# Merging hi and lo moving operands into full-bank matmuls for two of the seven block products in the fast FFN up projection

A Trainium2 kernel in raw Bass, reviewed for correctness before it was run.

## The reference

~~~python
import math
import jax, jax.numpy as jnp
from jax import lax
import numpy as np
D_MODEL = 1024
BATCH = 1
SEQ = 512
DEPTH = 2
CHUNK = 64
Q_BLOCK = 128
EPS = 1e-6
D_PLE = 256
D_FF = 2816
A_HEADS = 8
A_KV_HEADS = 2
A_HEAD_DIM = 64
A_WINDOW = 128
A_WINDOW_CHUNKS = A_WINDOW // CHUNK
S5_CH = 256
S5_GROUP = 16
S5_GROUPS = S5_CH // S5_GROUP
S5_STATE = 64
C_HEADS = 8
C_HEAD_DIM = 64
C_Q_RANK = 256
C_KV_RANK = 128
IDX_HEADS = 4
IDX_DIM = 64
TOPK_MAX = 256
D_HEADS = 4
D_HEAD_DIM = 64
EV_WIDTHS = (A_HEADS * A_HEAD_DIM, A_KV_HEADS * A_HEAD_DIM, A_KV_HEADS * A_HEAD_DIM, S5_CH)
EV_IN = A_HEADS * A_HEAD_DIM + 2 * A_KV_HEADS * A_HEAD_DIM + S5_CH
EV_OUT = A_HEADS * A_HEAD_DIM + S5_CH
OD_WIDTHS = (C_Q_RANK, C_KV_RANK, IDX_DIM, IDX_HEADS,
             2 * D_HEADS * D_HEAD_DIM, 2 * D_HEADS * D_HEAD_DIM, 2 * D_HEADS * D_HEAD_DIM)
OD_IN = C_Q_RANK + C_KV_RANK + IDX_DIM + IDX_HEADS + 6 * D_HEADS * D_HEAD_DIM
OD_OUT = C_HEADS * C_HEAD_DIM + 2 * D_HEADS * D_HEAD_DIM
kernel_name = 'hybrid_streaming_encoder'
def rms_norm(x, g):
    xf = x.astype(jnp.float32)
    y = xf * lax.rsqrt(jnp.mean(xf * xf, axis=-1, keepdims=True) + EPS)
    return (y * g.astype(jnp.float32)).astype(x.dtype)
def swiglu(h, w_gate, w_up, w_down):
    return (jax.nn.silu(h @ w_gate) * (h @ w_up)) @ w_down
def split_cols(z, widths):
    out, start = [], 0
    for w in widths:
        out.append(z[..., start:start + w])
        start += w
    return out
def to_blocks(a):
    b, t = a.shape[:2]
    return jnp.moveaxis(a.reshape(b, t // Q_BLOCK, Q_BLOCK, *a.shape[2:]), 1, 0)
def from_blocks(a):
    nb, b, qb = a.shape[:3]
    return jnp.moveaxis(a, 0, 1).reshape(b, nb * qb, *a.shape[3:])
def sliding_window_sink_attention(q, k, v, sinks):
    b, t = q.shape[:2]
    nc = t // CHUNK
    g = A_HEADS // A_KV_HEADS
    qc = q.reshape(b, nc, CHUNK, A_KV_HEADS, g, A_HEAD_DIM)
    kc = k.reshape(b, nc, CHUNK, A_KV_HEADS, A_HEAD_DIM)
    vc = v.reshape(b, nc, CHUNK, A_KV_HEADS, A_HEAD_DIM)
    def band(a):
        parts = [jnp.pad(a, ((0, 0), (j, 0), (0, 0), (0, 0), (0, 0)))[:, :nc]
                 for j in range(A_WINDOW_CHUNKS - 1, -1, -1)]
        return jnp.concatenate(parts, axis=2)
    kb, vb = band(kc), band(vc)
    s = jnp.einsum('bnqkgd,bnskd->bnkgqs', qc, kb).astype(jnp.float32) * (A_HEAD_DIM ** -0.5)
    src_chunk = (jnp.arange(nc)[:, None] - (A_WINDOW_CHUNKS - 1)
                 + jnp.arange(A_WINDOW_CHUNKS * CHUNK)[None, :] // CHUNK)
    valid = (src_chunk >= 0)[None, :, None, None, None, :]
    s = jnp.where(valid, s, -jnp.inf)
    sink = sinks.astype(jnp.float32).reshape(1, 1, A_KV_HEADS, g, 1, 1)
    m = jnp.maximum(jnp.max(s, axis=-1, keepdims=True), sink)
    e = jnp.exp(s - m)
    pr = e / (jnp.sum(e, axis=-1, keepdims=True) + jnp.exp(sink - m))
    o = jnp.einsum('bnkgqs,bnskd->bnqkgd', pr.astype(v.dtype), vb)
    return o.reshape(b, t, A_HEADS * A_HEAD_DIM)
def _complex_linear_combine(earlier, later):
    a1r, a1i, b1r, b1i = earlier
    a2r, a2i, b2r, b2i = later
    return (a1r * a2r - a1i * a2i, a1r * a2i + a1i * a2r,
            a2r * b1r - a2i * b1i + b2r, a2r * b1i + a2i * b1r + b2i)
def s5_mixer(u, lam_re, lam_im, log_dt, b_re, b_im, c_re, c_im, d_skip, w_glu):
    f32 = jnp.float32
    bsz, t = u.shape[:2]
    uf = u.astype(f32).reshape(bsz, t, S5_GROUPS, S5_GROUP)
    lr, li = lam_re.astype(f32), lam_im.astype(f32)
    dt = jnp.exp(log_dt.astype(f32))[:, None]
    mag = jnp.exp(lr * dt)
    ar, ai = mag * jnp.cos(li * dt), mag * jnp.sin(li * dt)
    den = lr * lr + li * li
    zr = ((ar - 1.0) * lr + ai * li) / den
    zi = (ai * lr - (ar - 1.0) * li) / den
    br, bi = b_re.astype(f32), b_im.astype(f32)
    bbr = zr[..., None] * br - zi[..., None] * bi
    bbi = zr[..., None] * bi + zi[..., None] * br
    xr = jnp.einsum('btgp,gnp->btgn', uf, bbr)
    xi = jnp.einsum('btgp,gnp->btgn', uf, bbi)
    shape = (1, t, S5_GROUPS, S5_STATE)
    elems = (jnp.broadcast_to(ar, shape), jnp.broadcast_to(ai, shape), xr, xi)
    _, _, sr, si = lax.associative_scan(_complex_linear_combine, elems, axis=1)
    y = (jnp.einsum('btgn,gpn->btgp', sr, c_re.astype(f32))
         - jnp.einsum('btgn,gpn->btgp', si, c_im.astype(f32))
         + d_skip.astype(f32) * uf)
    y = jax.nn.gelu(y.reshape(bsz, t, S5_CH))
    y = y * jax.nn.sigmoid(y @ w_glu.astype(f32))
    return y.astype(u.dtype)
def dsa_mixer(c_q, c_kv, k_idx, w_idx, q_norm, kv_norm, w_uq, w_uk, w_uv, w_qidx):
    f32 = jnp.float32
    b, t = c_q.shape[:2]
    topk = min(TOPK_MAX, t // 4)
    cq = rms_norm(c_q, q_norm)
    ckv = rms_norm(c_kv, kv_norm)
    q = (cq @ w_uq).reshape(b, t, C_HEADS, C_HEAD_DIM)
    q_lat = jnp.einsum('bthd,rhd->bthr', q, w_uk)
    q_idx = (cq @ w_qidx).reshape(b, t, IDX_HEADS, IDX_DIM)
    w_h = w_idx * (IDX_HEADS ** -0.5)
    key_pos = jnp.arange(t)
    def block(args):
        qi, ql, wh, blk = args
        pos = blk * Q_BLOCK + jnp.arange(Q_BLOCK)
        limit = (pos // CHUNK + 1) * CHUNK
        visible = key_pos[None, :] < limit[:, None]
        score = jnp.einsum('bqhd,bsd->bqhs', qi, k_idx).astype(f32) * (IDX_DIM ** -0.5)
        score = jnp.einsum('bqhs,bqh->bqs', jax.nn.relu(score), wh.astype(f32))
        score = jnp.where(visible[None], score, -jnp.inf)
        _, idx = lax.top_k(score, topk)
        sel_ok = idx < limit[None, :, None]
        c_sel = jax.vmap(lambda c, i: c[i])(ckv, idx)
        s = jnp.einsum('bqhr,bqkr->bqhk', ql, c_sel).astype(f32) * (C_HEAD_DIM ** -0.5)
        s = jnp.where(sel_ok[:, :, None, :], s, -jnp.inf)
        pr = jax.nn.softmax(s, axis=-1).astype(c_sel.dtype)
        ctx = jnp.einsum('bqhk,bqkr->bqhr', pr, c_sel)
        return jnp.einsum('bqhr,rhd->bqhd', ctx, w_uv)
    nb = t // Q_BLOCK
    out = lax.map(block, (to_blocks(q_idx), to_blocks(q_lat), to_blocks(w_h), jnp.arange(nb)))
    return from_blocks(out).reshape(b, t, C_HEADS * C_HEAD_DIM)
def diff_attention(q, k, v, lam_q1, lam_k1, lam_q2, lam_k2, head_norm, lam_init):
    f32 = jnp.float32
    b, t = q.shape[:2]
    lam = (jnp.exp(jnp.sum(lam_q1.astype(f32) * lam_k1.astype(f32)))
           - jnp.exp(jnp.sum(lam_q2.astype(f32) * lam_k2.astype(f32))) + lam_init)
    key_pos = jnp.arange(t)
    def block(args):
        qb, blk = args
        pos = blk * Q_BLOCK + jnp.arange(Q_BLOCK)
        visible = key_pos[None, :] < ((pos // CHUNK + 1) * CHUNK)[:, None]
        s = jnp.einsum('bqhjd,bshjd->bhjqs', qb, k).astype(f32) * (D_HEAD_DIM ** -0.5)
        a = jax.nn.softmax(jnp.where(visible, s, -jnp.inf), axis=-1)
        attn = a[:, :, 0] - lam * a[:, :, 1]
        return jnp.einsum('bhqs,bshe->bqhe', attn.astype(v.dtype), v)
    nb = t // Q_BLOCK
    o = from_blocks(lax.map(block, (to_blocks(q), jnp.arange(nb))))
    o = rms_norm(o, head_norm) * (1.0 - lam_init)
    return o.reshape(b, t, D_HEADS * 2 * D_HEAD_DIM)
def setup_inputs(seed: int = 0) -> dict:
    key = jax.random.key(seed)
    ks = iter(jax.random.split(key, 40))
    n_ev = (DEPTH + 1) // 2
    n_od = DEPTH // 2
    G, N, P = S5_GROUPS, S5_STATE, S5_GROUP
    def nrm(shape, scale):
        return jax.random.normal(next(ks), shape, jnp.float32) * scale
    def gain(shape):
        return 1.0 + nrm(shape, 0.02)
    x = nrm((BATCH, SEQ, D_MODEL), 1.0)
    p = nrm((DEPTH, BATCH, SEQ, D_PLE), 1.0)
    norms = gain((DEPTH, 4, D_MODEL))
    ffn_w_gate = nrm((DEPTH, 2, D_MODEL, D_FF), D_MODEL ** -0.5)
    ffn_w_up = nrm((DEPTH, 2, D_MODEL, D_FF), D_MODEL ** -0.5)
    ffn_w_down = nrm((DEPTH, 2, D_FF, D_MODEL), D_FF ** -0.5)
    ple_w_gate = nrm((DEPTH, D_MODEL, D_MODEL), D_MODEL ** -0.5)
    ple_w_proj = nrm((DEPTH, D_PLE, D_MODEL), D_PLE ** -0.5)
    ev_w_in = nrm((n_ev, D_MODEL, EV_IN), D_MODEL ** -0.5)
    ev_w_out = nrm((n_ev, EV_OUT, D_MODEL), EV_OUT ** -0.5)
    a_sinks = nrm((n_ev, A_HEADS), 0.5)
    s5_lam_re = -0.5 + nrm((n_ev, G, N), 0.01)
    s5_lam_im = (jnp.broadcast_to(math.pi * jnp.arange(N, dtype=jnp.float32), (n_ev, G, N))
                 + nrm((n_ev, G, N), 0.01))
    s5_log_dt = jax.random.uniform(next(ks), (n_ev, G), jnp.float32, math.log(1e-3), math.log(1e-1))
    s5_b_re = nrm((n_ev, G, N, P), P ** -0.5)
    s5_b_im = nrm((n_ev, G, N, P), P ** -0.5)
    s5_c_re = nrm((n_ev, G, P, N), (2 * N) ** -0.5)
    s5_c_im = nrm((n_ev, G, P, N), (2 * N) ** -0.5)
    s5_d = nrm((n_ev, G, P), 1.0)
    s5_w_glu = nrm((n_ev, S5_CH, S5_CH), S5_CH ** -0.5)
    od_w_in = nrm((n_od, D_MODEL, OD_IN), D_MODEL ** -0.5)
    od_w_out = nrm((n_od, OD_OUT, D_MODEL), OD_OUT ** -0.5)
    c_q_norm = gain((n_od, C_Q_RANK))
    c_kv_norm = gain((n_od, C_KV_RANK))
    c_w_uq = nrm((n_od, C_Q_RANK, C_HEADS * C_HEAD_DIM), C_Q_RANK ** -0.5)
    c_w_uk = nrm((n_od, C_KV_RANK, C_HEADS, C_HEAD_DIM), C_KV_RANK ** -0.5)
    c_w_uv = nrm((n_od, C_KV_RANK, C_HEADS, C_HEAD_DIM), C_KV_RANK ** -0.5)
    c_w_qidx = nrm((n_od, C_Q_RANK, IDX_HEADS * IDX_DIM), C_Q_RANK ** -0.5)
    d_lam_q1 = nrm((n_od, D_HEAD_DIM), 0.1)
    d_lam_k1 = nrm((n_od, D_HEAD_DIM), 0.1)
    d_lam_q2 = nrm((n_od, D_HEAD_DIM), 0.1)
    d_lam_k2 = nrm((n_od, D_HEAD_DIM), 0.1)
    d_head_norm = gain((n_od, 2 * D_HEAD_DIM))
    final_norm = gain((D_MODEL,))
    return {'x': x, 'p': p, 'norms': norms, 'ffn_w_gate': ffn_w_gate, 'ffn_w_up': ffn_w_up,
            'ffn_w_down': ffn_w_down, 'ple_w_gate': ple_w_gate, 'ple_w_proj': ple_w_proj,
            'ev_w_in': ev_w_in, 'ev_w_out': ev_w_out, 'a_sinks': a_sinks,
            's5_lam_re': s5_lam_re, 's5_lam_im': s5_lam_im, 's5_log_dt': s5_log_dt,
            's5_b_re': s5_b_re, 's5_b_im': s5_b_im, 's5_c_re': s5_c_re, 's5_c_im': s5_c_im,
            's5_d': s5_d, 's5_w_glu': s5_w_glu, 'od_w_in': od_w_in, 'od_w_out': od_w_out,
            'c_q_norm': c_q_norm, 'c_kv_norm': c_kv_norm, 'c_w_uq': c_w_uq, 'c_w_uk': c_w_uk,
            'c_w_uv': c_w_uv, 'c_w_qidx': c_w_qidx, 'd_lam_q1': d_lam_q1, 'd_lam_k1': d_lam_k1,
            'd_lam_q2': d_lam_q2, 'd_lam_k2': d_lam_k2, 'd_head_norm': d_head_norm,
            'final_norm': final_norm}
def reference(x, p, norms, ffn_w_gate, ffn_w_up, ffn_w_down, ple_w_gate, ple_w_proj,
              ev_w_in, ev_w_out, a_sinks, s5_lam_re, s5_lam_im, s5_log_dt, s5_b_re, s5_b_im,
              s5_c_re, s5_c_im, s5_d, s5_w_glu, od_w_in, od_w_out, c_q_norm, c_kv_norm,
              c_w_uq, c_w_uk, c_w_uv, c_w_qidx, d_lam_q1, d_lam_k1, d_lam_q2, d_lam_k2,
              d_head_norm, final_norm):
    b, t, _ = x.shape
    h = x
    for i in range(DEPTH):
        j = i // 2
        h = h + 0.5 * swiglu(rms_norm(h, norms[i, 0]), ffn_w_gate[i, 0], ffn_w_up[i, 0], ffn_w_down[i, 0])
        hn = rms_norm(h, norms[i, 1])
        if i % 2 == 0:
            zq, zk, zv, zu = split_cols(hn @ ev_w_in[j], EV_WIDTHS)
            o_a = sliding_window_sink_attention(
                zq.reshape(b, t, A_HEADS, A_HEAD_DIM),
                zk.reshape(b, t, A_KV_HEADS, A_HEAD_DIM),
                zv.reshape(b, t, A_KV_HEADS, A_HEAD_DIM), a_sinks[j])
            o_b = s5_mixer(zu, s5_lam_re[j], s5_lam_im[j], s5_log_dt[j], s5_b_re[j], s5_b_im[j],
                           s5_c_re[j], s5_c_im[j], s5_d[j], s5_w_glu[j])
            mix = jnp.concatenate([o_a, o_b], axis=-1) @ ev_w_out[j]
        else:
            cq, ckv, kidx, widx, dq, dk, dv = split_cols(hn @ od_w_in[j], OD_WIDTHS)
            o_c = dsa_mixer(cq, ckv, kidx, widx, c_q_norm[j], c_kv_norm[j], c_w_uq[j],
                            c_w_uk[j], c_w_uv[j], c_w_qidx[j])
            lam_init = 0.8 - 0.6 * math.exp(-0.3 * i)
            o_d = diff_attention(
                dq.reshape(b, t, D_HEADS, 2, D_HEAD_DIM),
                dk.reshape(b, t, D_HEADS, 2, D_HEAD_DIM),
                dv.reshape(b, t, D_HEADS, 2 * D_HEAD_DIM),
                d_lam_q1[j], d_lam_k1[j], d_lam_q2[j], d_lam_k2[j], d_head_norm[j], lam_init)
            mix = jnp.concatenate([o_c, o_d], axis=-1) @ od_w_out[j]
        h = h + mix
        h = h + 0.5 * swiglu(rms_norm(h, norms[i, 2]), ffn_w_gate[i, 1], ffn_w_up[i, 1], ffn_w_down[i, 1])
        gate = jax.nn.sigmoid(rms_norm(h, norms[i, 3]) @ ple_w_gate[i])
        h = h + gate * (p[i] @ ple_w_proj[i])
    return rms_norm(h, final_norm)
_drawn_inputs = setup_inputs
def setup_inputs(seed=0):
    import zlib
    import numpy as np
    out = dict(_drawn_inputs(seed))
    spreads = {}
    factors = {'a_sinks': 8.0,
     's5_lam_re': 8.0,
     's5_lam_im': 2.698,
     's5_log_dt': 2.872,
     's5_b_re': 3.719,
     's5_b_im': 3.673,
     's5_c_re': 3.687,
     's5_c_im': 3.732,
     'c_q_norm': 7.604,
     'c_kv_norm': 8.0,
     'd_lam_q1': 5.243,
     'd_lam_q2': 8.0,
     'd_head_norm': 8.0,
     'final_norm': 2.837}
    for name, (base, spread) in spreads.items():
        noise = np.random.default_rng([zlib.crc32(name.encode()), seed]).standard_normal(out[name].shape)
        drawn = base * np.exp(spread * noise) if base else spread * noise
        out[name] = __import__('jax').numpy.asarray(drawn.astype(out[name].dtype))
    for name, factor in factors.items():
        out[name] = (out[name] * factor).astype(out[name].dtype)
    return out
~~~

## The kernel before

This version passed the check below.

Parts that the change does not touch are left out, as marked.

~~~python
from contextlib import ExitStack
import math
import concourse.bass as bass
from concourse import mybir
F32 = mybir.dt.float32
F32R = mybir.dt.float32r
I32 = mybir.dt.int32
ACT = mybir.ActivationFunctionType
ALU = mybir.AluOpType
AX_X = mybir.AxisListType.X
MULT, ADD, SUB = ALU.mult, ALU.add, ALU.subtract
P = 128
D = 1024
T = 512
FF = 2816
KD = D // P
NF = FF // P
BLOCKS = 8
SLOTS = 4
AHEAD = 2
EPS = 1e-6
GROUP = 4
QB = 128
NQ = T // QB
CH = 64
HD = 64
SCALE = HD ** -0.5
HEADS = 8
MASKED = -1e30
LOWEST = -3e38
KEEP = 128
PLE_K = 2
LAM_INIT = 0.8 - 0.6 * math.exp(-0.3)
NORMS = 9
# ... lines 35 to 39 left out
FFN_UP, FFN_DOWN = 2 * NF, NF
PLAINS = (6, 6, 6, 6)
PLAIN_BANKS = ((0, 1), (2, 3), (5, 6), (0, 1), (2, 3), (0, 1))
SQUARED = (2, 6)
FAST_BEFORE = tuple(sum(NF - p for p in PLAINS[:f]) for f in range(4))
HALF = T // 2
KH = KD // 2
EV_IN, EV_OUT, OD_IN, OD_OUT = 8, 6, 16, 8
PLE_ORDER = ("P0", "G0", "G1", "G2", "G3", "G4", "P1", "G5", "G6", "G7")
LENGTHS = (FFN_UP + FFN_DOWN, EV_IN, EV_OUT, FFN_UP + FFN_DOWN, len(PLE_ORDER),
           FFN_UP + FFN_DOWN, OD_IN, OD_OUT, FFN_UP + FFN_DOWN, len(PLE_ORDER))
STARTS = tuple(sum(LENGTHS[:i]) for i in range(len(LENGTHS) + 1))
CHUNKS = STARTS[-1]
TWO_PI = (6.28125, 0.0019340515, 1.2556659e-06)
LN2 = (0.693359375, -2.12194440e-04)
ROUND = 1.5 * 2.0 ** 23
IDX = 4
CHOOSING = tuple(m for m in range(NQ) if (m + 1) * QB > KEEP)
ROUNDS = KEEP // 8
OD_IN_ORDER = (0, 1, 2, 3) + tuple(4 * kind + i for i in range(4) for kind in (1, 2, 3))
OD_OUT_ORDER = ((0, 2), (0, 3), (1, 2), (1, 3), (0, 0), (0, 1), (1, 0), (1, 1))
D_UNITS = 4 * NQ
UNITS = D_UNITS + NQ * HEADS // 2
GROUPS = UNITS + 3
Z_GROUPS = 12
C_PREP = tuple([(kind, i) for i in range(4) for kind in ("q", "k")] + [("v", i) for i in range(4)])
C_PREP_AT = {12: (0, 1), 13: (2, 3), 14: (4, 5), 15: (6, 7), 16: (8,), 18: (9,), 20: (10,), 22: (11,)}
D_TURNS = {24: (0, 1), 26: (2, 3)}
C_HIGH = {23: 0, 27: 1, 31: 2}
D_TILES = {29: 0, 30: 1, 31: 2, 32: 3, 33: 4}
LAST_TILES = (5, 6, 7)
SELECTS = {4: 1, 6: 1, 7: 5, 8: 5, 9: 4, 10: 4, 11: 4, 12: 3, 13: 4, 14: 1}
GROUP_SELECTS = {12: 2, 13: 2, 14: 2, 15: 2, 16: 2, 17: 2, 18: 1, 19: 1, 20: 1, 21: 1, 22: 1, 23: 1, 24: 1,
                 25: 1, 26: 1, 27: 1}
STEPS = ROUNDS + 2
DVE_AHEAD = 6
# ... lines 76 to 85 left out
def keys_of(u):
    kind, a, b = unit_of(u)
    return ((b if kind == "d" else a) + 1) * QB
def chunk_at(place):
    if STARTS[6] <= place < STARTS[7]:
        return STARTS[6] + OD_IN_ORDER[place - STARTS[6]]
    if STARTS[7] <= place < STARTS[8]:
        group, m = OD_OUT_ORDER[place - STARTS[7]]
        return STARTS[7] + group * (OD_OUT // 2) + m
    return place
def encoder(nc, A, out):
    with ExitStack() as ctx:
        def sb(name, shape, dt=F32):
            where = nc.sbuf_base
            return ctx.enter_context(nc.sbuf_tensor(name, shape, dt)), where
        def sem(name):
            return ctx.enter_context(nc.semaphore(name))
        h, _ = sb("h", [P, KD, T])
        x_hi, at_x = sb("x_hi", [P, KD, T], F32R)
        x_lo, at_x_lo = sb("x_lo", [P, KD, T], F32R)
        act_hi, at_hi = sb("act_hi", [P, NF * T], F32R)
        act_lo, at_lo = sb("act_lo", [P, NF * T], F32R)
        raw, _ = sb("raw", [P, SLOTS, BLOCKS, P])
        w_hi, _ = sb("w_hi", [P, SLOTS, BLOCKS, P], F32R)
        w_lo, _ = sb("w_lo", [P, SLOTS, BLOCKS, P], F32R)
        t1, at_t1 = sb("t1", [P, 2, T])
        t2, at_t2 = sb("t2", [P, 2, T])
        square, at_square = sb("square", [P, 2, T])
        std, at_std = sb("std", [P, T])
        sumsq, at_sumsq = sb("sumsq", [P, T])
        rstd, _ = sb("rstd", [P, T])
        ident, _ = sb("ident", [P, P])
        ones, _ = sb("ones", [P, P])
        minus, _ = sb("minus", [P, 1])
        gains, _ = sb("gains", [P, NORMS, KD])
        eps, _ = sb("eps", [P, 1])
        s5_par, _ = sb("s5_par", [P, 3, S5_J])
        sc, _ = sb("sc", [P, 40, S5_J])
# ... lines 124 to 225 left out
        ps = ctx.enter_context(nc.psum_tensor("ps", [P, 8, T], F32))
        scratch_u = nc.dram_tensor("scratch_u", [S5_G * S5_P, S5_L, S5_C], F32).ap()
        scratch_y = nc.dram_tensor("scratch_y", [S5_G * S5_P, S5_L, S5_C], F32).ap()
# ... lines 229 to 244 left out
        rstd_ready = sem("rstd_ready")
        tile_done = sem("tile_done")
        z_ready = sem("z_ready")
        p_loaded = sem("p_loaded")
        p_hi_ready = sem("p_hi_ready")
        p_ready = sem("p_ready")
        ple_scaled = sem("ple_scaled")
        ple_gate = sem("ple_gate")
        ple_term = sem("ple_term")
        x_free = sem("x_free")
        stored = sem("stored")
        out_ready = sem("out_ready")
        end = {n: sem(f"end_{n}") for n in ("square", "sums", "std", "rstd", "diag", "spread",
                                            "copied", "gained", "out")}
        ffn_sems = {n: sem(f"ffn_{n}") for n in (
            "gate_scaled", "silu_done", "up_scaled", "prod_done", "act_hi_ready", "act_ready")}
        fast = {n: sem(f"fast_{n}") for n in (
            "x_gained", "x_normed", "x_sums", "x_hi", "x_ready", "w_sums", "t_hi",
            "t_ready", "product", "copied")}
        tab = sem("tab")
        tab_act = sem("tab_act")
        tab_pe = sem("tab_pe")
        tab_taps = sem("tab_taps")
        tab_zero = sem("tab_zero")
        tab_c = sem("tab_c")
        tab_moved = sem("tab_moved")
        tab_in = sem("tab_in")
        glu_loaded = sem("glu_loaded")
        pads_ready = sem("pads_ready")
        u_moved = sem("u_moved")
        u_sorted = sem("u_sorted")
        y_moved = sem("y_moved")
        s5 = {n: sem(f"s5_{n}") for n in ("x_done", "step", "state_ready", "y_done", "y_copied",
                                          "skip_done", "gelu_done", "glu_done", "gate_ready",
                                          "prod_done", "hi_ready", "lo_ready")}
        ev = {n: sem(f"ev_{n}") for n in ("v_turned", "v_ready", "scores", "max", "bias", "exp",
                                          "sink_exp", "recip", "normed", "turned",
# ... lines 282 to 294 left out
        def split_hi(act, first, j, i=0):
# ... lines 296 to 299 left out
            if not isinstance(i, int) or first + 4 * i + j >= SLOTS:
                act.wait_ge(chunk_used, i * 4 + (first + j - SLOTS + 1))
            act.activation(w_hi[:, slot], raw[:, slot], ACT.Copy).then_inc(hi_ready, 1)
        def split_lo(dve, first, j, i=0):
            if isinstance(i, int) and first + 4 * i + j >= CHUNKS:
# ... lines 305 to 307 left out
            dve.tensor_tensor(w_lo[:, slot], raw[:, slot], w_hi[:, slot].bitcast(F32), SUB)\
               .then_inc(split_ready, 1)
        def counted(each, f, i, b, n):
            return i * (2 * each) + (each * (b - PLAINS[f] + FAST_BEFORE[f]) + n)
        def halves_of(first, b):
# ... lines 313 to 315 left out
            return {"own": slice(turn, turn + 2), "B11": turn, "B21": turn + 1,
                    "T13": slice((turn + 2), (turn + 4)), "T1": turn + 2, "T3": turn + 3,
                    "T24": slice(t2, t4 + 1, t4 - t2), "T2": t2, "T4": t4,
                    "B22": (turn + 7) % (2 * SLOTS)}
        def banks_of(b):
            return ((5, 6, 7), (0, 1, 2))[b % 2]
        def quarter(a, o):
            rows = slice(0, KH) if o == 4 else slice(KH, KD)
            return a[:, rows, slice(HALF, T) if o == 6 else slice(0, HALF)]
# ... lines 325 to 328 left out
        AFTER = 8
        POOL_OUT = 2
# ... lines 331 to 352 left out
        def ffn_up_dve(dve, f, n, first):
# ... lines 354 to 356 left out
            def gate(t):
                dve.wait_ge(chunk_used, first + 2 * t + 1)
                dve.tensor_tensor(t1[:, t % 2], ps[:, PLAIN_BANKS[t][0]], rstd[:], MULT)\
                   .then_inc(s["gate_scaled"], 1)
            def up(t):
                dve.wait_ge(chunk_used, first + 2 * t + 2)
                dve.tensor_tensor(t2[:, t % 2], ps[:, PLAIN_BANKS[t][1]], rstd[:], MULT)\
                   .then_inc(s["up_scaled"], 1)
            def plain_product(t):
                dve.wait_ge(s["up_scaled"], t + 1 + NF * f)
                dve.wait_ge(s["silu_done"], t + 1 + NF * f)
                dve.tensor_tensor(act_f[:, t * T:(t + 1) * T], t2[:, t % 2], t1[:, t % 2], MULT)\
                   .then_inc(s["prod_done"], 1)
            def normalised(pair):
                rows = slice(2 * pair, 2 * pair + 2)
                dve.wait_ge(fast["x_gained"], KD * f + 2 * pair + 2)
                dve.tensor_tensor(xn[:, rows], xn[:, rows],
                                  rstd[:].unsqueeze(1).to_broadcast([P, 2, T]), MULT)\
                   .then_inc(fast["x_normed"], 1)
            def weight_sums(i, b):
# ... lines 377 to 380 left out
                dve.tensor_tensor(w_sum[:, 0:2], own[:, 0:4:3],
                                  own[:, 2].unsqueeze(1).to_broadcast([P, 2, T]), ADD)\
                   .then_inc(fast["w_sums"], 1)
                dve.wait_ge(fast["w_sums"], counted(3, f, i, b, 1))
                dve.tensor_tensor(w_sum[:, 2], w_sum[:, 0], own[:, 3], ADD)\
                   .then_inc(fast["w_sums"], 1)
                dve.wait_ge(fast["w_sums"], counted(3, f, i, b, 2))
                dve.tensor_tensor(w_sum[:, 3], w_sum[:, 2], own[:, 1], ADD)\
                   .then_inc(fast["w_sums"], 1)
            def sums_lo(i, b, which):
                at = halves_of(first, b)[("T24", "T13")[which]]
                src = w_sum[:, 2:4] if which == 0 else w_sum[:, 0:2]
                turned = isinstance(i, int) and 2 * i + b < plain + 2
                dve.wait_ge(fast["t_hi"], counted(2, f, i, b, 2 - which if turned else 1 + which))
                dve.tensor_tensor(wf_lo[:, at], src, wf_hi[:, at].bitcast(F32), SUB)\
                   .then_inc(fast["t_ready"], 1)
            def own_lo(i, b, which):
                slot = slot_of(first, 2 * b)
                at = halves_of(first, b)[("own", "B22")[which]]
                src = raw_half[:, 2 * slot:2 * slot + 2] if which == 0 else raw_half[:, 2 * slot + 3]
                dve.wait_ge(hi_ready, i * 4 + (first + 2 * b + which + 1))
                dve.tensor_tensor(wf_lo[:, at], src, wf_hi[:, at].bitcast(F32), SUB)\
                   .then_inc(split_ready, 1)
            def gate_left(i, b):
                dve.wait_ge(fast["product"], counted(5, f, i, b, 4))
                dve.wait_ge(fast["copied"], counted(4, f, i, b, 1))
                dve.tensor_tensor(t1[:, b % 2, 0:HALF], ps[:, banks_of(b)[1], 0:HALF],
                                  part_sum[:, 0, HALF:], ADD).then_inc(s["gate_scaled"], 1)
            def up_right(i, b):
                dve.wait_ge(fast["copied"], counted(4, f, i, b, 4))
                dve.tensor_tensor(t2[:, b % 2, HALF:], part_sum[:, 3, HALF:], part_sum[:, 1, HALF:],
                                  ADD)
            def up_left(i, b):
                dve.wait_ge(chunk_used, i * 4 + (first + 2 * b + 1))
                dve.tensor_tensor(t2[:, b % 2, 0:HALF], ps[:, banks_of(b)[2], 0:HALF],
                                  part_sum[:, 2, HALF:], ADD).then_inc(s["up_scaled"], 1)
            def product(i, b):
                dve.wait_ge(s["up_scaled"], i * 2 + (b + 1) + NF * f)
                dve.wait_ge(s["silu_done"], i * 2 + (b + 1) + NF * f)
                dve.scalar_tensor_tensor(out=act_f[:, bass.ds((i * 2 + b) * T, T)],
                                         in0=t2[:, b % 2], scalar=-1.0, in1=t1[:, b % 2],
                                         op0=MULT, op1=MULT).then_inc(s["prod_done"], 1)
            def residual_sums():
                done = 4 * f
                right, left = slice(HALF, T), slice(0, HALF)
                upper, lower = slice(0, KH), slice(KH, KD)
# ... lines 427 to 429 left out
                dve.tensor_tensor(x_sum[:, 2], xn[:, upper, left], xn[:, upper, right], SUB)\
                   .then_inc(fast["x_sums"], 1)
                dve.wait_ge(fast["x_sums"], done + 1)
                dve.scalar_tensor_tensor(out=x_sum[:, 1], in0=x_sum[:, 0], scalar=-1.0,
                                         in1=xn[:, upper, left], op0=MULT, op1=SUB)\
                   .then_inc(fast["x_sums"], 1)
                dve.wait_ge(fast["x_sums"], done + 3)
                dve.scalar_tensor_tensor(out=x_sum[:, 3], in0=x_sum[:, 1], scalar=-1.0,
                                         in1=xn[:, lower, left], op0=MULT, op1=SUB)\
                   .then_inc(fast["x_sums"], 1)
            def residual_lo(o):
                dve.wait_ge(fast["x_hi"], 7 * f + o + 1)
                if o < 4:
                    dst, src, hi = xs_lo[:, o], x_sum[:, o], xs_hi[:, o]
                elif o == 4:
                    dst, src, hi = corner_lo[:], quarter(xn, o), corner_hi[:]
                else:
                    dst, src, hi = (quarter(a, o) for a in (x_lo, xn, x_hi))
                dve.tensor_tensor(dst, src, hi.bitcast(F32), SUB).then_inc(fast["x_ready"], 1)
            def opening_tile():
                weight_sums(pair, 1)
                gate_left(pair, 0)
                own_lo(pair, 1, 0)
                sums_lo(pair, 1, 1)
                up_right(pair, 0)
                sums_lo(pair, 1, 0)
                own_lo(pair, 1, 1)
                up_left(pair, 0)
                product(pair, 0)
            def fast_tile(i, b):
                weight_sums(i, b + 1)
                sums_lo(i, b + 1, 0)
                gate_left(i, b)
                own_lo(i, b + 1, 0)
                up_right(i, b)
                sums_lo(i, b + 1, 1)
                own_lo(i, b + 1, 1)
                up_left(i, b)
                product(i, b)
            def last_tile(i, b):
                act_low(dve, f, 0)
                act_low(dve, f, 1)
                gate_left(i, b)
                split_lo(dve, first, FFN_UP)
                up_right(i, b)
                split_lo(dve, first, FFN_UP + 1)
                up_left(i, b)
                product(i, b)
            def passage_of_six():
                split_lo(dve, first, 2)
                split_lo(dve, first, 3)
                if n != 4:
                    split_lo(dve, first, 4)
                if n == 0:
                    split_lo(dve, first, 5)
                reciprocal_root(dve, n)
                gate(0)
                up(0)
                normalised(0)
                normalised(1)
                if n == 4:
                    split_lo(dve, first, 4)
                if n:
                    split_lo(dve, first, 5)
                plain_product(0)
                normalised(2)
# ... lines 496 to 578 left out
        def down_dve(dve, n, first, steps, q, scale, after=None, early={}, beside=(), split=0, f=None):
            def update(k):
# ... lines 581 to 583 left out
                else:
                    dve.wait_ge(chunk_used, first + steps * (group + 1))
                dve.scalar_tensor_tensor(out=h[:, k], in0=ps[:, (4, 0)[group] + d], scalar=scale,
                                         in1=h[:, k], op0=MULT, op1=ADD).then_inc(h_ready, 1)
# ... lines 588 to 611 left out
        def embedding_lo(dve, layer):
            dve.wait_ge(p_hi_ready, layer + 1)
            dve.tensor_tensor(p_lo[:], p_raw[:], p_hi[:].bitcast(F32), SUB).then_inc(p_ready, 1)
        def ple_dve(dve, layer, n, first, last=False):
            def finish_halves(k):
                for half in range(2):
                    cols = slice(half * T // 2, (half + 1) * T // 2)
                    dve.wait_ge(ple_gate, KD * layer + k + 1 + half)
                    dve.tensor_tensor(t2[:, k % 2, cols], ps[:, 4 + k % GROUP, cols],
                                      t1[:, k % 2, cols], MULT).then_inc(ple_term, 1)
                    dve.wait_ge(ple_term, KD * layer + k + 1 + half)
                    dve.tensor_tensor(h[:, k, cols], h[:, k, cols], t2[:, k % 2, cols], ADD)\
# ... lines 624 to 630 left out
            for j, what in enumerate(PLE_ORDER):
                if what != "G1":
                    split_lo(dve, first, AHEAD + j)
                if what[0] == "G":
# ... lines 635 to 638 left out
                    if k == KD - 1 and n + 1 < NORMS - 1:
                        for tile in range(KD - 2):
                            gained_lo(dve, n + 1, tile)
                    dve.wait_ge(chunk_used, first + j + 1)
                    if k >= GROUP:
                        dve.wait_ge(chunk_used, first + PLE_ORDER.index("P1") + 1)
                    if last and k == KD - 1:
                        for half in range(2):
                            cols = slice(half * T // 2, (half + 1) * T // 2)
                            dve.tensor_tensor(t1[:, k % 2, cols], ps[:, k % GROUP, cols],
                                              rstd[:, cols], MULT).then_inc(ple_scaled, 1)
                        finish_halves(k)
                        continue
# ... lines 652 to 656 left out
            if n + 1 < NORMS - 1:
                gained_lo(dve, n + 1, KD - 1)
        def scale_tile(dve, n, first, j, bank, dsts):
            dve.wait_ge(chunk_used, first + j + 1)
            for dst, rows in dsts:
                last = dve.tensor_tensor(dst, ps[rows, bank], rstd[rows], MULT)
# ... lines 663 to 754 left out
        AR, AI, UR, UI, DEN, ZR, ZI, TA, TB = range(20, 29)
        SINKS = 36
        LAM = 30
        TAB = {}
        def row(r, n=1):
            return sc[:, r:r + n]
        FULL = [P, S5_J, S5_P]
# ... lines 762 to 1277 left out
        def sum_squares(pool, n, between=None):
            done = sums_before(n)
            for k in range(KD - 1 if n == NORMS - 1 else KD):
# ... lines 1281 to 1290 left out
                else:
                    pool.tensor_tensor(square[:, k % 2], h[:, k], h[:, k], MULT)\
                        .then_inc(sum_step, 1)
                    done += 1
                    pool.wait_ge(sum_step, done)
                pool.tensor_tensor(sumsq[:], sumsq[:], square[:, k % 2], ADD).then_inc(sum_step, 1)
                done += 1
                pool.wait_ge(sum_step, done)
        def s5_loads(pool):
            pool.wait_ge(chunk_used, STARTS[0] + FFN_UP)
            for dst, name in ((b_re, "s5_b_re"), (b_im, "s5_b_im"), (c0_re, "s5_c_re"),
                              (c0_im, "s5_c_im")):
                pool.dma_start(dst[:], A[name]).then_inc(tab_in, 16)
        def placed_zero(pool):
            pool.wait_ge(chunk_used, STARTS[0] + FFN_UP + NF // 2 + 6)
            pool.memset(placed[:], 0.0).then_inc(tab_zero, 1)
        def ev_pool(pool):
# ... lines 1308 to 1311 left out
            for m in range(NQ):
                if m == 2:
                    pool.wait_ge(chunk_used, STARTS[2])
                    pool.dma_start(w_glu[:], A["w_glu"]).then_inc(glu_loaded, 16)
                pool.wait_ge(ev["recip"], m + 1)
# ... lines 1317 to 1319 left out
        def load_embedding(pool, layer, segment):
            pool.wait_ge(chunk_used, STARTS[segment + 1] - NF // 2 + 3)
            pool.dma_start(p_raw[:], A["pT"][layer].rearrange("(k p) t -> p k t", p=P))\
                .then_inc(p_loaded, 16)
        def od_pool(pool):
            pool.wait_ge(chunk_used, STARTS[6])
            for dst, name in ((w_qidx, "w_qidx"), (w_uq, "w_uq"), (w_uk, "w_uk"), (w_uv, "w_uv"),
                              (lam_vec, "lam_vec")):
# ... lines 1328 to 1361 left out
        def _(pool):
# ... lines 1363 to 1371 left out
            sum_squares(pool, 1, placed_zero)
            pool.wait_ge(chunk_used, STARTS[1])
            ev_pool(pool)
            sum_squares(pool, 2)
# ... lines 1376 to 1384 left out
            for k in range(POOL_OUT):
                pool.tensor_scalar(result[:, k], h[:, k], gains[:, 8, k:k + 1], None, MULT)\
                    .then_inc(end["gained"], 1)
            pool.wait_ge(end["copied"], 1)
            pool.wait_ge(end["gained"], POOL_OUT)
            for k in range(POOL_OUT):
# ... lines 1391 to 1403 left out
        def act_high(act, f, t, first=None):
            span = slice(t * T, (t + 1) * T)
            act.wait_ge(ffn_sems["prod_done"], t + 1 + NF * f)
            if t >= 2:
                act.wait_ge(chunk_used, first - 1)
            act.activation(act_hi[:, span], act_f[:, span], ACT.Copy)\
               .then_inc(ffn_sems["act_hi_ready"], 1)
# ... lines 1411 to 1413 left out
        def ffn_up_act(act, f, n, first, split=True):
# ... lines 1415 to 1417 left out
            def silu(tile):
                act.wait_ge(s["gate_scaled"], tile + 1 + NF * f)
                act.activation(t1[:, tile % 2], t1[:, tile % 2], ACT.Silu).then_inc(s["silu_done"], 1)
            def gained(ks):
                if n == 0:
# ... lines 1423 to 1426 left out
            def own_hi(i, b, which):
# ... lines 1428 to 1431 left out
                if isinstance(i, int) and 2 * i + b == plain:
                    act.wait_ge(chunk_used, first + 2 * plain - (3, 0)[which])
                elif which == 0:
                    act.wait_ge(fast["product"], counted(5, f, i, b - 1, 4))
                else:
                    act.wait_ge(chunk_used, i * 4 + (first + 2 * b - 1))
                act.activation(wf_hi[:, at], src, ACT.Copy).then_inc(hi_ready, 1)
            def sums_hi(i, b, which):
                at = halves_of(first, b)[("T24", "T13")[which]]
                src = w_sum[:, 2:4] if which == 0 else w_sum[:, 0:2]
                if isinstance(i, int) and 2 * i + b == plain:
                    act.wait_ge(chunk_used, first + 2 * plain - (1, 2)[which])
                else:
                    act.wait_ge(fast["product"], counted(5, f, i, b - 1, (3, 5)[which]))
                act.wait_ge(fast["w_sums"], counted(3, f, i, b, (3, 1)[which]))
                act.activation(wf_hi[:, at], src, ACT.Copy).then_inc(fast["t_hi"], 1)
            def copy_part(i, b, which):
                bank = banks_of(b)[(0, 2, 0, 0)[which]]
                act.wait_ge(fast["product"], counted(5, f, i, b, (1, 2, 3, 5)[which]))
                act.wait_ge(s["up_scaled" if which else "gate_scaled"], i * 2 + b + NF * f)
                act.activation(part_sum[:, which, HALF:], ps[:, bank, 0:HALF],
                               ACT.Copy).then_inc(fast["copied"], 1)
            def silu_left(i, b):
                act.wait_ge(s["gate_scaled"], i * 2 + (b + 1) + NF * f)
                act.activation(t1[:, b % 2, 0:HALF], t1[:, b % 2, 0:HALF], ACT.Silu)
            def silu_right(i, b):
                act.wait_ge(chunk_used, i * 4 + (first + 2 * b + 2))
                act.wait_ge(s["prod_done"], i * 2 + (b - 1) + NF * f)
                act.activation(t1[:, b % 2, HALF:], ps[:, banks_of(b)[0], 0:HALF], ACT.Silu)\
                   .then_inc(s["silu_done"], 1)
            def residual_hi(o):
                if o < 4:
                    act.wait_ge(fast["x_sums"], 4 * f + (1, 3, 3, 4)[o])
                    dst, src = xs_hi[:, o], x_sum[:, o]
                else:
                    if o == 4:
                        act.wait_ge(fast["x_normed"], 4 * f + 4)
                        dst = corner_hi[:]
                    else:
                        act.wait_ge(chunk_used, first + 2 * plain)
                        dst = quarter(x_hi, o)
                    src = quarter(xn, o)
                act.activation(dst, src, ACT.Copy).then_inc(fast["x_hi"], 1)
            def opening_tile():
                copy_part(pair, 0, 0)
                copy_part(pair, 0, 1)
                copy_part(pair, 0, 2)
# ... lines 1479 to 1496 left out
            def last_tile(i, b):
# ... lines 1498 to 1501 left out
                copy_part(i, b, 2)
                act.wait_ge(fast["product"], counted(5, f, i, b, 4))
                split_hi(act, first, FFN_UP)
                copy_part(i, b, 3)
# ... lines 1506 to 1606 left out
        def embedding_hi(act, layer):
            act.wait_ge(p_loaded, 16 * (layer + 1))
            act.activation(p_hi[:], p_raw[:], ACT.Copy).then_inc(p_hi_ready, 1)
        def ple_act(act, layer, n, first, last=False):
            for j, what in enumerate(PLE_ORDER):
                if what != "G1":
                    split_hi(act, first, AHEAD + j)
                if what[0] == "G":
# ... lines 1615 to 1629 left out
                    act.wait_ge(ple_scaled, KD * layer + k + 1)
                    act.activation(t1[:, k % 2], t1[:, k % 2], ACT.Sigmoid).then_inc(ple_gate, 1)
            if n + 1 < NORMS - 1:
                act.wait_ge(chunk_used, first + len(PLE_ORDER))
                gained_hi(act, n + 1, KD - 1)
        def s5_turned_act(act):
# ... lines 1636 to 1641 left out
        def s5_taps_act(act):
            act.wait_ge(tab_pe, 5)
            act.activation(taps[:], ps[0:S5_P, 4:8].rearrange("p b (g x) -> p (b g) x", g=4),
                           ACT.Copy).then_inc(tab_taps, 1)
        def ev_in_act(act, n, first):
            split_hi(act, first, AHEAD)
            split_hi(act, first, AHEAD + 1)
            root(act, n)
            for j in range(EV_IN - 1):
                split_hi(act, first, AHEAD + 2 + j)
                if j == 1:
                    for t in range(S5_T):
                        act.wait_ge(z_ready, t + 1)
                        act.activation(u_sc[:, t], u_ch[:, t].rearrange("p (c s) -> p s c", s=S5_L),
                                       ACT.Copy).then_inc(u_sorted, 1)
                if j == 4:
                    act.wait_ge(ev["v_turned"], 1)
                    act.activation(v_band[:], ps[:, 6:8].rearrange("p b (n x) -> p (b n) x", n=4),
                                   ACT.Copy).then_inc(ev["v_ready"], 1)
                    exps(act, 0)
                if j == 5:
# ... lines 1663 to 1676 left out
        def turned(act, i):
            if i == 0:
                act.wait_ge(tab_moved, 16 * S5_L)
            for kv in range(2):
                act.wait_ge(ev["turned"], 2 * i + kv + 1)
                act.activation(prob_t[:, i % 2, 4 * kv:4 * kv + 4],
                               ps[:, ev_turn_bank(i) + kv].rearrange("p (m q) -> p m q", m=NQ),
                               ACT.Copy).then_inc(ev["turned_copied"], 1)
        def out_hi(act, i):
            act.wait_ge(ev["pv"], i + 1)
# ... lines 1687 to 1713 left out
        def od_act(act):
# ... lines 1715 to 1753 left out
            def d_out(u, squared):
# ... lines 1755 to 1757 left out
                if not squared:
                    act.wait_ge(od_s["pv"], u + 1)
                    act.activation(o_d[:, hh], ps[:, 7], ACT.Copy).then_inc(od_s["d_raw"], 1)
                    return
                act.wait_ge(od_s["d_raw"], 5 * hh + 1)
# ... lines 1763 to 1845 left out
        def _(act):
# ... lines 1847 to 1889 left out
            act.wait_ge(end["spread"], 2)
            act.activation(rstd[:], ps[:, 2], ACT.Copy).then_inc(end["copied"], 1)
        def in_chunk(pe, first, j, bank, i=0, n=None, rhs=(x_hi, x_lo), between=None, freed=None,
                     rows=range(KD)):
            slot = slot_of(first, j)
# ... lines 1895 to 1912 left out
            if rows[-1] == KD - 1:
                last.then_inc(chunk_used, 1)
        def down_chunk(pe, first, j, group, start, stop_, rhs_hi, rhs_lo, i=0, whole=True,
                       inside={}):
            slot = slot_of(first, j)
            pe.wait_ge(split_ready, i * 4 + (first + j + 1))
            for d in range(GROUP):
# ... lines 1920 to 1927 left out
                if stop_ and d < GROUP - 1 and whole:
                    last.then_inc(tile_done, 1)
            last.then_inc(chunk_used, 1)
        def squares(pe, n):
            if n == 0:
# ... lines 1933 to 1936 left out
        def ffn_up_pe(pe, f, n, first):
# ... lines 1938 to 1944 left out
            plain = PLAINS[f]
            for j in range(2 if n == 4 else 0, 2 * plain):
                t, half = divmod(j, 2)
                before = [e for e in range(t) if PLAIN_BANKS[e] == PLAIN_BANKS[t]]
                if before:
                    pe.wait_ge(s[("gate_scaled", "up_scaled")[half]], before[-1] + 1 + NF * f)
                in_chunk(pe, first, j, PLAIN_BANKS[t][half], n=n if j == 0 else None)
                if j == (0 if n in SQUARED else 1):
                    squares(pe, n)
            def product(bank, at, hi, lo, start, stop, done):
                for k in range(KH):
                    cols = slice(k * P, (k + 1) * P)
                    for part, (w, x) in enumerate(((wf_hi, hi), (wf_hi, lo), (wf_lo, hi))):
                        last = pe.matmul(ps[:, bank, 0:HALF], w[:, at, cols], x[:, k],
                                         start=(start and k == 0 and part == 0),
                                         stop=(stop and k == KH - 1 and part == 2),
                                         skip_group_check=True)
                last.then_inc(done, 1)
            def fast_tile(i, b):
                first_bank, left_bank, right_bank = banks_of(b)
                at = halves_of(first, b)
                def mixed(o):
                    return xs_hi[:, o], xs_lo[:, o]
                def unmixed(o):
                    if o == 4:
                        return corner_hi, corner_lo
                    return quarter(x_hi, o), quarter(x_lo, o)
                pe.wait_ge(split_ready, i * 4 + (first + 2 * b + 1))
                pe.wait_ge(fast["x_ready"], 7 * f + 5)
                pe.wait_ge(s["silu_done"], i * 2 + (b - 1) + NF * f)
                product(first_bank, at["B11"], *unmixed(4), True, False, fast["product"])
                turned = isinstance(i, int) and 2 * i + b < plain + 2
                pe.wait_ge(fast["t_ready"], counted(2, f, i, b, 1 if turned else 2))
                pe.wait_ge(s["up_scaled"], i * 2 + (b - 1) + NF * f)
                product(right_bank, at["T1"], *mixed(0), True, False, fast["product"])
                if turned:
                    pe.wait_ge(fast["t_ready"], counted(2, f, i, b, 2))
                pe.wait_ge(fast["copied"], counted(4, f, i, b, 1))
                product(first_bank, at["T2"], *mixed(1), False, False, fast["product"])
                pe.wait_ge(fast["x_ready"], 7 * f + 6)
                pe.wait_ge(s["gate_scaled"], i * 2 + (b - 1) + NF * f)
                product(left_bank, at["B21"], *unmixed(5), True, True, fast["product"])
                pe.wait_ge(fast["copied"], counted(4, f, i, b, 3))
                product(first_bank, at["T3"], *mixed(2), False, False, fast["product"])
                pe.wait_ge(split_ready, i * 4 + (first + 2 * b + 2))
                product(right_bank, at["B22"], *mixed(3), False, True, chunk_used)
                pe.wait_ge(fast["x_ready"], 7 * f + 7)
                pe.wait_ge(fast["copied"], counted(4, f, i, b, 4))
                product(first_bank, at["T4"], *unmixed(6), False, True, chunk_used)
            fast_tile(plain // 2, 0)
            fast_tile(plain // 2, 1)
            with pe.Fori(plain // 2 + 1, NF // 2, 1) as i:
                fast_tile(i, 0)
                fast_tile(i, 1)
        def down_pe(pe, first, steps, ready, between={}, tiles=None, inside={}):
            for group in range(2):
                begin = first + steps * group
                def rhs(a, m):
                    return lambda row: a[:, bass.ds((m * 2 + row) * T, T)]
                def static(a, m):
                    return lambda row: a[:, (m * 2 + row) * T:(m * 2 + row + 1) * T]
                def chunk(m):
                    if group == 0:
                        ready(pe, m)
                    rhs_hi, rhs_lo = static(act_hi, m), static(act_lo, m)
                    if tiles and m < 2:
                        rhs_hi, rhs_lo = ((lambda row, part=part: part[2 * m + row][:])
# ... lines 2012 to 2036 left out
        def ple_pe(pe, layer, n, first):
            for j, what in enumerate(PLE_ORDER):
                k = int(what[1])
                if what[0] == "P":
# ... lines 2041 to 2047 left out
                    for d in range(GROUP):
                        for row in range(2):
                            b = row * GROUP + d
                            for part, (w, x) in enumerate(((w_hi, p_hi), (w_hi, p_lo), (w_lo, p_hi))):
                                last = pe.matmul(ps[:, 4 + d], w[:, slot, b], x[:, row],
                                                 start=(row == 0 and part == 0),
                                                 stop=(row == 1 and part == 2))
                    last.then_inc(chunk_used, 1)
                    continue
                if k == 3:
# ... lines 2058 to 2164 left out
        def y_part(pe, c, state, last):
# ... lines 2166 to 2172 left out
            if last:
                done.then_inc(s5["y_done"], 1)
        EV_INSIDE = {4: {4: v_turn_pe},
                     5: {1: lambda pe: scores(pe, 0), 3: s5_x_pe},
# ... lines 2177 to 2516 left out
def kernel(**inputs):
# ... lines 2518 to 2522 left out
    A = {k: nc.dram_tensor("in_" + k, v.shape, mybir.dt.from_np(v.dtype), kind="ExternalInput").ap()
         for k, v in arrays.items()}
    out = nc.dram_tensor("out", (D, T), F32, kind="ExternalOutput").ap()
# ... lines 2526 to 2529 left out
~~~

## The change

The fast FFN tiles run each block product as three 256-column matmuls: high by high, high by low, low by high. For the two products whose right-hand sides are unmixed quarters kept in `x_hi` and `x_lo`, the change stores `x_hi` and `x_lo` side by side in `x_parts`. One 512-column matmul then multiplies the high weights with both parts, and the cross term lands in the upper half of the bank. DVE and ACT fold the two halves afterwards, and the elementwise product of a tile moves into the next tile so that DVE does not wait for the longer gate path.

~~~diff
--- before.py
+++ after.py
@@ -100,10 +100,11 @@
             return ctx.enter_context(nc.sbuf_tensor(name, shape, dt)), where
         def sem(name):
             return ctx.enter_context(nc.semaphore(name))
         h, _ = sb("h", [P, KD, T])
-        x_hi, at_x = sb("x_hi", [P, KD, T], F32R)
-        x_lo, at_x_lo = sb("x_lo", [P, KD, T], F32R)
+        x_parts, at_x = sb("x_parts", [P, 2, KD, T], F32R)
+        x_hi, x_lo = x_parts[:, 0], x_parts[:, 1]
+        at_x_lo = at_x + 4 * KD * T
         act_hi, at_hi = sb("act_hi", [P, NF * T], F32R)
         act_lo, at_lo = sb("act_lo", [P, NF * T], F32R)
         raw, _ = sb("raw", [P, SLOTS, BLOCKS, P])
         w_hi, _ = sb("w_hi", [P, SLOTS, BLOCKS, P], F32R)
@@ -259,9 +260,9 @@
         ffn_sems = {n: sem(f"ffn_{n}") for n in (
             "gate_scaled", "silu_done", "up_scaled", "prod_done", "act_hi_ready", "act_ready")}
         fast = {n: sem(f"fast_{n}") for n in (
             "x_gained", "x_normed", "x_sums", "x_hi", "x_ready", "w_sums", "t_hi",
-            "t_ready", "product", "copied")}
+            "t_ready", "product", "copied", "folded", "half_copied", "right_scaled")}
         tab = sem("tab")
         tab_act = sem("tab_act")
         tab_pe = sem("tab_pe")
         tab_taps = sem("tab_taps")
@@ -403,10 +404,18 @@
                    .then_inc(split_ready, 1)
             def gate_left(i, b):
                 dve.wait_ge(fast["product"], counted(5, f, i, b, 4))
                 dve.wait_ge(fast["copied"], counted(4, f, i, b, 1))
-                dve.tensor_tensor(t1[:, b % 2, 0:HALF], ps[:, banks_of(b)[1], 0:HALF],
-                                  part_sum[:, 0, HALF:], ADD).then_inc(s["gate_scaled"], 1)
+                left = ps[:, banks_of(b)[1]]
+                dve.tensor_tensor(t1[:, b % 2, 0:HALF], left[:, 0:HALF],
+                                  part_sum[:, 0, HALF:], ADD).then_inc(fast["folded"], 1)
+                dve.wait_ge(fast["folded"], counted(1, f, i, b, 1))
+                dve.tensor_tensor(t1[:, b % 2, 0:HALF], left[:, HALF:], t1[:, b % 2, 0:HALF],
+                                  ADD).then_inc(s["gate_scaled"], 1)
+            def gate_right(i, b):
+                dve.wait_ge(fast["half_copied"], counted(1, f, i, b, 1))
+                dve.tensor_tensor(t1[:, b % 2, HALF:], ps[:, banks_of(b)[0], 0:HALF],
+                                  t1[:, b % 2, HALF:], ADD).then_inc(fast["right_scaled"], 1)
             def up_right(i, b):
                 dve.wait_ge(fast["copied"], counted(4, f, i, b, 4))
                 dve.tensor_tensor(t2[:, b % 2, HALF:], part_sum[:, 3, HALF:], part_sum[:, 1, HALF:],
                                   ADD)
@@ -454,27 +463,30 @@
                 up_right(pair, 0)
                 sums_lo(pair, 1, 0)
                 own_lo(pair, 1, 1)
                 up_left(pair, 0)
-                product(pair, 0)
+                gate_right(pair, 0)
             def fast_tile(i, b):
                 weight_sums(i, b + 1)
+                product(i, b - 1)
                 sums_lo(i, b + 1, 0)
                 gate_left(i, b)
                 own_lo(i, b + 1, 0)
                 up_right(i, b)
                 sums_lo(i, b + 1, 1)
                 own_lo(i, b + 1, 1)
                 up_left(i, b)
-                product(i, b)
+                gate_right(i, b)
             def last_tile(i, b):
+                product(i, b - 1)
                 act_low(dve, f, 0)
                 act_low(dve, f, 1)
                 gate_left(i, b)
                 split_lo(dve, first, FFN_UP)
                 up_right(i, b)
                 split_lo(dve, first, FFN_UP + 1)
                 up_left(i, b)
+                gate_right(i, b)
                 product(i, b)
             def passage_of_six():
                 split_lo(dve, first, 2)
                 split_lo(dve, first, 3)
@@ -1456,9 +1468,12 @@
                 act.activation(t1[:, b % 2, 0:HALF], t1[:, b % 2, 0:HALF], ACT.Silu)
             def silu_right(i, b):
                 act.wait_ge(chunk_used, i * 4 + (first + 2 * b + 2))
                 act.wait_ge(s["prod_done"], i * 2 + (b - 1) + NF * f)
-                act.activation(t1[:, b % 2, HALF:], ps[:, banks_of(b)[0], 0:HALF], ACT.Silu)\
+                act.activation(t1[:, b % 2, HALF:], ps[:, banks_of(b)[0], HALF:], ACT.Copy)\
+                   .then_inc(fast["half_copied"], 1)
+                act.wait_ge(fast["right_scaled"], counted(1, f, i, b, 1))
+                act.activation(t1[:, b % 2, HALF:], t1[:, b % 2, HALF:], ACT.Silu)\
                    .then_inc(s["silu_done"], 1)
             def residual_hi(o):
                 if o < 4:
                     act.wait_ge(fast["x_sums"], 4 * f + (1, 3, 3, 4)[o])
@@ -1959,21 +1974,30 @@
                                          start=(start and k == 0 and part == 0),
                                          stop=(stop and k == KH - 1 and part == 2),
                                          skip_group_check=True)
                 last.then_inc(done, 1)
+            def paired(bank, at, both, start, stop, done):
+                for k in range(KH):
+                    cols = slice(k * P, (k + 1) * P)
+                    pe.matmul(ps[:, bank], wf_hi[:, at, cols], both[:, :, k],
+                              start=(start and k == 0), stop=False, skip_group_check=True)
+                    last = pe.matmul(ps[:, bank, 0:HALF], wf_lo[:, at, cols], both[:, 0, k],
+                                     start=False, stop=(stop and k == KH - 1),
+                                     skip_group_check=True)
+                last.then_inc(done, 1)
             def fast_tile(i, b):
                 first_bank, left_bank, right_bank = banks_of(b)
                 at = halves_of(first, b)
                 def mixed(o):
                     return xs_hi[:, o], xs_lo[:, o]
-                def unmixed(o):
-                    if o == 4:
-                        return corner_hi, corner_lo
-                    return quarter(x_hi, o), quarter(x_lo, o)
+                def corner():
+                    return corner_hi, corner_lo
+                def both(o):
+                    return x_parts[:, :, KH:KD, slice(HALF, T) if o == 6 else slice(0, HALF)]
                 pe.wait_ge(split_ready, i * 4 + (first + 2 * b + 1))
                 pe.wait_ge(fast["x_ready"], 7 * f + 5)
                 pe.wait_ge(s["silu_done"], i * 2 + (b - 1) + NF * f)
-                product(first_bank, at["B11"], *unmixed(4), True, False, fast["product"])
+                product(first_bank, at["B11"], *corner(), True, False, fast["product"])
                 turned = isinstance(i, int) and 2 * i + b < plain + 2
                 pe.wait_ge(fast["t_ready"], counted(2, f, i, b, 1 if turned else 2))
                 pe.wait_ge(s["up_scaled"], i * 2 + (b - 1) + NF * f)
                 product(right_bank, at["T1"], *mixed(0), True, False, fast["product"])
@@ -1982,16 +2006,16 @@
                 pe.wait_ge(fast["copied"], counted(4, f, i, b, 1))
                 product(first_bank, at["T2"], *mixed(1), False, False, fast["product"])
                 pe.wait_ge(fast["x_ready"], 7 * f + 6)
                 pe.wait_ge(s["gate_scaled"], i * 2 + (b - 1) + NF * f)
-                product(left_bank, at["B21"], *unmixed(5), True, True, fast["product"])
+                paired(left_bank, at["B21"], both(5), True, True, fast["product"])
                 pe.wait_ge(fast["copied"], counted(4, f, i, b, 3))
                 product(first_bank, at["T3"], *mixed(2), False, False, fast["product"])
                 pe.wait_ge(split_ready, i * 4 + (first + 2 * b + 2))
                 product(right_bank, at["B22"], *mixed(3), False, True, chunk_used)
                 pe.wait_ge(fast["x_ready"], 7 * f + 7)
                 pe.wait_ge(fast["copied"], counted(4, f, i, b, 4))
-                product(first_bank, at["T4"], *unmixed(6), False, True, chunk_used)
+                paired(first_bank, at["T4"], both(6), False, True, chunk_used)
             fast_tile(plain // 2, 0)
             fast_tile(plain // 2, 1)
             with pe.Fori(plain // 2 + 1, NF // 2, 1) as i:
                 fast_tile(i, 0)
~~~

## The check

The check is the build for the chip, then a run in the instruction-level simulator with its race detector on. The run must end, and the outputs must be finite and agree with the reference within bounds. The ways it can end:

A. it passes
B. a data race: two accesses to the same memory (SBUF, PSUM or DRAM) that nothing orders, a PSUM bank conflict among them
C. a semaphore race: a wait that different increments can meet, or an increment or clear that is not ordered with a wait and can change what the wait sees
D. deadlock or hang: instructions wait on each other for ever, whether the build finds the cycle, the simulator stops, or the run times out
E. NaN or inf turns up in an output or on the way
F. wrong values: finite, but they differ from the reference by more than the check allows
G. a read of memory that was never written or still holds another tile's data, or an access out of bounds
H. the build refuses the kernel: no space, an operand or instruction that the hardware rules do not allow, or a check of the builder such as low-precision accumulation
I. the chip stops the program with an error

## The review, before the run

**Layout.** `x_parts` is [P, 2, 8, 512] fp32r. `at_x_lo = at_x + 4 * KD * T` is 16384 bytes further on, where the second tensor sat before, so overlays built on either address do not move. `both(5)` and `both(6)` take rows KH:KD, columns 0:256 and 256:512, the same regions `quarter` gives `residual_hi` and `residual_lo`. `both[:, :, k]` is [P, 2, 256], so 512 moving columns fill one bank. Output `ps[:, bank]` is [P, 512]: the element counts agree but the ranks differ, which leaves a small builder risk.

**Written bits.** This is the doubtful place. `paired(left_bank, ...)` opens with start over the full bank, so both halves are overwritten. `paired(first_bank, at["T4"], both(6), False, True, ...)` never starts columns 256:512. It relies on the start in B11, which writes only 0:256. The Trainium skill's "PSUM — Partial Sum Buffer" page says a first matmul clears the bits of the whole 2 KiB bank in the quadrants written. T2 and T3 touch only 0:256, so the upper bits are still clear at T4. At k=0 the upper half overwrites and the lower half accumulates; k=1..3 accumulate in both. The low-by-high matmul adds to 0:256. No stale tile leaks in.

**PSUM reuse**, with t = 2i+b.
- The left bank is rewritten after `gate_scaled` ≥ t-1. That increment now sits on the second op of `gate_left`, after both halves of tile t-2 are read.
- The first bank is rewritten after `silu_done` ≥ t-1. That increment follows both ACT's copy of the upper half and DVE's `gate_right`.
- In the first bank, ACT's read comes before DVE's, ordered by `half_copied`. ACT's second activation reads SBUF only, so the two do not collide.
- From plain to fast, tile 6 uses banks 5, 6, 7 and tile 7 uses 0, 1, 2. The existing waits, `up_scaled` included, already cover full-width plain reads.
- At the end, the explicit `product(i, b - 1)` stays ahead of `act_low`, so the down projection still starts after tile 20's banks are read.

**Counts.** `counted(1, f, i, b, 1)` for f=0, i=3, b=0 is 6-6+1 = 1, then one more per tile; f=1 starts from 16. Each new semaphore has one increment per tile from one engine.

**Moved product.** `product(i, -1)` waits for 2i + NF·f, the count of tile 2i-1. It writes `act_f` at (2i-1)·T and uses buffer -1 % 2 = 1. Tile 6 runs in fast tile 7, tile 20 in `last_tile`, and tile 21 at its end, so none is lost or repeated. `silu_right(t)` needs product t-2, which DVE issues in tile t-1. `gate_left(t)` rewrites a `t1` half that product t-2 has read, and an `up_scaled` wait lies between, as before. A later write to `act_f` can only be safer for anything overlaid there.

**t1 hazards.** The fold in `gate_left` waits on `folded` before reading its own result. ACT's upper-half copy waits on `prod_done`. DVE adds after `half_copied`, and ACT applies Silu after `right_scaled`. Each instruction has one PSUM input.

**Deadlock.** `silu_right(t)` now waits for DVE, which first passes `own_lo(t+1, 1)` and so needs `own_hi(t+1, 1)` from ACT. That is a cycle if ACT issues `own_hi` after `silu_right`. The ACT body is not shown, but `own_hi` waits for B22 of tile t, which PE issues before T4, and `silu_right` waits for T4. DVE's old order, `own_lo`, `up_left`, `product`, agrees with `own_hi` coming first. In `last_tile`, `split_hi` of `FFN_UP + 1` should likewise precede `silu_right`, since DVE splits it before `up_left`.

**Numerics.** The same three partial products are summed with one more fp32 addition, and the sign handling is untouched.

Least trusted: T4's unstarted upper half, then the unseen ACT order and the 2-D output against a 3-D moving operand. The documented bank-wide clear closes the first, and the engine order is consistent.

A 82%, B 4%, C 1%, D 4%, E 1%, F 3%, G 1%, H 4%, I 0%

Forecast: A

## The result

The version failed with a data race.

~~~text
RaceCondition: Single-core race (core 0)
WRITE(w_sum_141) without proper synchronization with prior op READ(w_sum_141) which is DVE instruction #75, but this WRITE is only synchronized with DVE instructions through #73.
Prior Instruction I-331 : DVE TensorTensor wait:S[fast_t_hi]>=3 out=[dt.float32r@w_lo_set+1024:[[4096, 128], [1, 1024]]] in=[dt.float32@w_sum_141_set:[[2048, 128], [1, 1024]], dt.float32@w_hi_set+1024:[[4096, 128], [1, 1024]]] op=AluOpType.subtract  update:S[fast_t_ready]++1
Current Instruction I-344 : DVE TensorTensor wait:S[raw_loaded1]>=80 out=[dt.float32@w_sum_141_set:[[2048, 128], [1, 1024]]] in=[dt.float32@raw_set:[[4096, 128], [1536, 2], [1, 512]], dt.float32@raw_set+1024:[[4096, 128], [0, 2], [1, 512]]] op=AluOpType.add  update:S[fast_w_sums]++1
~~~

## The repair

A later version passed the same check. Against the failing version:

~~~diff
--- before.py
+++ after.py
@@ -460,18 +460,19 @@
                 gate_left(pair, 0)
                 own_lo(pair, 1, 0)
                 sums_lo(pair, 1, 1)
                 up_right(pair, 0)
                 sums_lo(pair, 1, 0)
                 own_lo(pair, 1, 1)
                 up_left(pair, 0)
                 gate_right(pair, 0)
             def fast_tile(i, b):
+                dve.wait_ge(fast["t_ready"], counted(2, f, i, b, 2))
                 weight_sums(i, b + 1)
                 product(i, b - 1)
                 sums_lo(i, b + 1, 0)
                 gate_left(i, b)
                 own_lo(i, b + 1, 0)
                 up_right(i, b)
                 sums_lo(i, b + 1, 1)
                 own_lo(i, b + 1, 1)
                 up_left(i, b)
~~~

## Why

**The two instructions.** Both are on DVE and both use `w_sum[:, 0:2]`.

- The prior one reads 1024 elements of `w_sum` and waits for `fast_t_hi` ≥ 3. That is `sums_lo(pair, 1, 1)` in `opening_tile`. With f=0, i=3, b=1 and the `turned` count, `counted(2, f, i, b, 1)` is 12 - 10 + 1 = 3.
- The current one adds raw blocks with step 1536 to a broadcast block. That is the first operation of `weight_sums`, the one with `own[:, 0:4:3]`. It reads from `raw_set` at offset 0, which fits chunk 16 in slot 0, so tile 8. This is `weight_sums(3, 2)`, the first statement of the DVE `fast_tile` for b=1.

So the sums of tile 8 overwrite the sums of tile 7. The checker needs proof that the tile 7 read has finished, even though both instructions are on one engine.

**What gave the proof before.** `opening_tile` and `fast_tile` ended with `product`. It opens with `dve.wait_ge(s["up_scaled"], i * 2 + (b + 1) + NF * f)`. DVE itself increments `up_scaled`, in `up_left`, which comes after both `sums_lo` calls for the next tile. Waiting there showed DVE that its own work had finished through `up_left`. The next `weight_sums` came after that wait.

**What the change did.** `opening_tile` and `fast_tile` now end with `gate_right`, and in `fast_tile` the call `product(i, b - 1)` stands below `weight_sums(i, b + 1)`. The last wait before `weight_sums` is now on `half_copied`. The overwrite itself also waits on `raw_loaded1`, and by the report neither wait reaches past #73.

ACT raises `half_copied` for tile 6 after PE has finished T4 of tile 6. Neither of them waits there for a tile 7 `t_ready`, because PE takes those in its next tile. The newest DVE result this chain carries is the `gate_scaled` increment of `gate_left(pair, 0)`, which `silu_left` waits for.

In `opening_tile` the second operation of `gate_left` comes first, then `own_lo(pair, 1, 0)`, then `sums_lo(pair, 1, 1)`. If each operation takes one number, they are #73, #74 and #75. That matches "only synchronized with DVE instructions through #73". Where ACT issues `silu_left` is inferred, since its tile bodies are left out.

`fast_tile` also reads `w_sum[:, 0:2]` after `gate_left` and ends with `gate_right`, so the gap recurs in the loop. The second and third sums are ordered, because each waits on `w_sums` for the sum before it.

**The repair.** It is one line at the top of the DVE `fast_tile`: `dve.wait_ge(fast["t_ready"], counted(2, f, i, b, 2))`. For i=3, b=1 it waits for 12 - 10 + 2 = 4. `t_ready` rises once per `sums_lo`, twice per tile, so 4 means that both reads of tile 7's sums are done. This restores the missing order in the dependency itself, so it is a cure and not a silenced check. It cannot block: both increments come earlier in DVE's own code. `last_tile` calls no `weight_sums` and needs no such wait.

The repair touches nothing else. `x_parts`, `paired`, `gate_right` and the upper half of T4 stayed as they were and passed, so they were not the fault.

Moving `product(i, b - 1)` above `weight_sums(i, b + 1)` should also restore the order, since its `up_scaled` wait covers both reads (not run). It would put back a wait on `silu_done` before the sums.

**Not settled.** The calls around the DVE tiles and the opening lines of `weight_sums` are left out. The failing run stopped at its first report, so it shows nothing about values.

## On a chip

Probably only the checker objects. The Trainium skill's "VectorE: DVE Perf Modes" page says that one intervening DVE op removes the measured same-engine stale read, and here five operations stand between the read and the overwrite. That measurement is for read-after-write; nothing shown measures an overwrite after a read, and no chip run is shown.

## The review in hindsight

The review chose A and gave B 4%. The step that went wrong is "Moved product". It followed what `product` writes and counts, and said: "none is lost or repeated", and "A later write to `act_f` can only be safer". That assumed the only effects of moving it were on its own data. Its waits moved with it, and whether they had ordered the code that used to follow was not checked.

The review did see one such role, "an `up_scaled` wait lies between, as before", but only for `t1`. It never mentions `w_sum`.

The printed code pointed to the gap. `weight_sums(i, b + 1)` now precedes `product(i, b - 1)`. `sums_lo` of the previous tile reads `w_sum[:, 0:2]`. The waits printed between them are on `hi_ready`, `chunk_used` and `half_copied` (in `opening_tile` also `copied` and `t_hi`), and no printed producer of these waits for a `t_ready` of that tile. The opening lines of `weight_sums` are left out, so a guard there could not be excluded by reading alone. That called for an open doubt about `w_sum`, not silence. The work on written bits and bank reuse held up, since the repaired version kept those lines.

## What to carry to other kernels

When an operation moves, list the waits that move with it, and for every instruction that used to follow them find which wait now orders its buffers. A wait on a semaphore that the same engine raises may be the only proof of order for a scratch tile which the moved operation never names. Check same-engine overwrite-after-read like any other hazard, because the race detector asks for a wait or an explicit drain there too.
